# A change to a kernel

A Trainium2 kernel in raw Bass. Each change is traced through the code before it is run; then its result is given, and at the end why.

## The inputs

From the reference program:

~~~python
D_MODEL = 1024
BATCH = 1
SEQ = 512
DEPTH = 2
CTX_LEN = 256
GRID_W = 64
D_MIX = D_MODEL
W_ATTN = D_MIX // 4
W_FOURIER = D_MIX // 4
W_CONV = D_MIX // 4
W_POOL = D_MIX // 4
HEAD_DIM = 64
N_Q_HEADS = W_ATTN // HEAD_DIM
N_KV_HEADS = 2
Q_PER_KV = N_Q_HEADS // N_KV_HEADS
N_FOURIER_HEADS = 4
FOURIER_HEAD_DIM = W_FOURIER // N_FOURIER_HEADS
CONV_WIDTH = 31
POOL_WINDOWS = (2, 4, 8, 16)
POOL_GROUP = W_POOL // len(POOL_WINDOWS)
D_FF = -(-(8 * D_MODEL) // (3 * 256)) * 256
ROPE_THETA = 10000.0
Q_BLOCK = 128
EPS = 1e-6
ATTN_SCALE = HEAD_DIM ** -0.5
OFF_Q = 0
OFF_K = OFF_Q + N_Q_HEADS * HEAD_DIM
OFF_V = OFF_K + N_KV_HEADS * HEAD_DIM
OFF_F = OFF_V + N_KV_HEADS * HEAD_DIM
OFF_C = OFF_F + W_FOURIER
OFF_P = OFF_C + 2 * W_CONV
D_IN = OFF_P + W_POOL
RET_HEADS = 8
RET_DK = 64
RET_DV = 128
RET_CHUNK = 128
CONV_W = 1024
CONV_K = 3
MLA_HEADS = 8
MLA_NOPE = 128
MLA_ROPE = 64
MLA_DV = 128
Q_LORA = 384
KV_LORA = 256
ATTN_BLOCK = 128
ROPE_BASE = 10000.0
def setup_inputs(seed=0):
    out = dict(first_inputs(seed))
    for name, value in second_inputs(seed + 1).items():
        if name != "x":
            out[name + "_2"] = value
    return out
def setup_inputs(seed=0):
    import zlib
    import numpy as np
    out = dict(_drawn_inputs(seed))
    spreads = {}
    factors = {'g_norm1': 3.294,
     'q_norm_g': 8.0,
     'k_norm_g': 8.0,
     'conv_dw_b': 4.54,
     'conv_ln_g': 6.771,
     'conv_ln_b': 6.039,
     'pool_scale': 5.072,
     'post_norm_2': 3.716,
     'even_conv_b_2': 30.727,
     'ret_gn_2': 6.412,
     'q_a_norm_2': 8.0,
     'kv_a_norm_2': 4.925}
    for name, (base, spread) in spreads.items():
        noise = np.random.default_rng([zlib.crc32(name.encode()), seed]).standard_normal(out[name].shape)
        drawn = base * np.exp(spread * noise) if base else spread * noise
        out[name] = __import__('jax').numpy.asarray(drawn.astype(out[name].dtype))
    for name, factor in factors.items():
        out[name] = (out[name] * factor).astype(out[name].dtype)
    return out
~~~

## The kernel

This version passes the check below. Parts that the changes do not touch are left out, as marked.

~~~python
from contextlib import ExitStack
import numpy as np
import concourse.bass as bass
from concourse import mybir
F32 = mybir.dt.float32
F32R = mybir.dt.float32r
BF16 = mybir.dt.bfloat16
I32 = mybir.dt.int32
ALU = mybir.AluOpType
ACT = mybir.ActivationFunctionType
AX = mybir.AxisListType
P = 128
NX, NC = 512, 256
# ... lines 14 to 19 left out
RING = 4
SBUF_END = 229312
CONV = 31
HALO = CONV // 2
# ... lines 24 to 27 left out
ACC_AT = [0, NX + 2 * HALO]
# ... lines 29 to 33 left out
        self.name, self.kc, self.n, self.j0, self.at = name, kc, n, j0, at
# ... lines 35 to 49 left out
GEMM = {g.name: g for g in GEMMS}
# ... lines 51 to 84 left out
BANK, RANK = bank_table()
# ... lines 86 to 117 left out
        before = mod_before(k)
# ... lines 119 to 133 left out
TWO_FIRST = ("win0", "fin00", "oin")
THIRD = {GEMM[name].j0 + 2: name for name in TWO_FIRST}
# ... lines 136 to 148 left out
ORDER = ring_order()
# ... lines 150 to 190 left out
def chunk_base(l, i):
    return (28 if l else 0) + sum(len(pieces(pair)) for pair in pairs1(l)[:i])
def sum_column(l, i, qb, a):
    return 8 * sum(e < i for e in pair_ends(l)) + 2 * (pairs1(l)[i][1] % NX // P + qb) + a
def pair_ends(l):
    return {3: (0, 0, NX), 4: (0, NX, NC), 8: (2, 0, NX), 9: (2, NX, NC)} if l == 0 else {3: (0, 0, NX), 7: (2, 0, NX)}
# ... lines 197 to 218 stand in the diff
    for i in range(len(pairs1(l)) + 1):
        order += [s for s in BETWEEN[l].get((i, "a"), []) if s[0] in ("wf", "pool", "pointwise")]
        if i - 1 in ends:
            order.append(("end", i - 1))
        for c in range(3):
            order += [s for s in BETWEEN[l].get((i, c), []) if s[0] in ("wf", "pool", "pointwise")]
    return {what: k for k, what in enumerate(order)}
units2 = [(hp, qb) for hp in range(4) for qb in (0, 3, 1, 2)]
PT_AT = (0, 512, 896, 1152)
RET_STEPS = [((0, 0, 512),), ((1, 512, 384), (3, 896, 128)), ((2, 1024, 256),)]
QK_ORDER = (0, 4, 1, 5, 2, 6, 3, 7)
def mix_ops(l):
    return len(mix_order(l))
FOLDS = 6
TURN_OF = (0, 2, 1, 3)
SQUARE_AT = (1, 4, 5, 6, 7, 0, 2, 3)
SPLIT_LOW = ("fin00", "win1", "fin10", "eqk")
OPS, _at = {}, 0
for _name, _n in (("win0", 8), ("mix0", mix_ops(0)), ("fin00", 8), ("win1", 8), ("mix1", mix_ops(1)),
                  ("fin10", 8), ("eqk", 8), ("eg", 8), ("econv", 8), ("oin", 8), ("latent", 5), ("attn", 8), ("end", 0)):
    OPS[_name] = _at
    _at += _n
def build_program(nc, d):
    stack = ExitStack()
    with stack:
# ... lines 244 to 247 left out
        def sb(name, width, dt=F32):
# ... lines 249 to 255 left out
        XL = sb("operand_lo", DC * NT, F32R)[:, :].rearrange("p (c t) -> p c t", c=DC)
# ... lines 257 to 276 left out
        ident, ones = co("ident"), co("ones")
# ... lines 278 to 292 left out
        wf = smallw[:, 0:512].rearrange("p (k m) -> p k m", k=2)
# ... lines 294 to 296 left out
        W = [sb(f"work{s}", NT) for s in range(8)]
# ... lines 298 to 303 left out
        dft = [at("dft_x", 1024, F32, scratch_lo + 2 * NT * 4), at("dft_c", 512, F32, scratch_hi + 2 * NT * 4)]
        folds = W[7][:, :].rearrange("p (a t) -> p a t", a=2)
        LN = (glu[:, 0, :], glu[:, 1, :], W[6], W[6])
# ... lines 307 to 405 left out
        def ps(name, width):
            return stack.enter_context(nc.psum_tensor(name, [P, width], F32))
        F, S = ps("prod0", 1024), ps("prod1", 2048)
        G = [F, S[:, 0:1024]]
        M0, M1, MM = S[:, 1024:2048], ps("misc1", 512), ps("misc2", 512)
        UB4 = M0[:, 0:HN], M0[:, 512:512 + HN], M1[:, 0:HN], MM[:, 0:HN]
        def sem(name):
            return stack.enter_context(nc.semaphore(name))
# ... lines 414 to 431 left out
        sq_ready, sq_used, sd_ready, rs_ready = sem("sq_ready"), sem("sq_used"), sem("sd_ready"), sem("rs_ready")
        square_ready, square_added = sem("square_ready"), sem("square_added")
        t_ready, operand, operand_lo, odd_lo = sem("t_ready"), sem("operand"), sem("operand_lo"), sem("odd_lo")
# ... lines 435 to 444 left out
        pair_scores, pair_negmax, pair_exp, pair_turned, pair_copied, pair_weighed = (
            sem("pair_scores"), sem("pair_negmax"), sem("pair_exp"), sem("pair_turned"), sem("pair_copied"),
# ... lines 447 to 455 left out
        ln_sum, ln_centered, ln_scaled, ln_act, pool_ready = (
            sem("ln_sum"), sem("ln_centered"), sem("ln_scaled"), sem("ln_act"), sem("pool_ready"))
# ... lines 458 to 524 left out
        def _(sp):
            sp.dma_start(par[:, :], d["par"]).then_inc(par_landed, 16)
            for s in range(4):
                sp.dma_start(X[:, 2 * s:2 * s + 2, :], d["xt"][:, 2 * s:2 * s + 2, :]).then_inc(x_landed[s], 16)
            def slot(r):
                if r < RING:
                    return
                kind, i = ORDER[r - RING]
                if kind == "panel" and i in HALVED:
# ... lines 534 to 536 left out
                    sp.wait_ge(w_lo, 3 * u + 2 + odd)
                    sp.wait_ge(sum_lo, 4 * u + (1 if odd else 4))
                elif kind == "panel":
                    sp.wait_ge(lo_ready, NTH[i])
                else:
                    sp.wait_ge(mod_step, mods_done(i))
            def load_mod(k):
                r = PLACE["mod", k]
                slot(r)
                sp.dma_start(ring[r % RING][:, 0:DC * P], d["wmod"][k - MOD_PE]).then_inc(ring_landed[r % RING], 16)
            def load_panel(j):
                r, g = PLACE["panel", j], next(g for g in GEMMS if j < g.j0 + g.n)
                slot(r)
                sp.dma_start(ring[r % RING][:, 0:g.kc * P], d[f"w{g.kc}"][g.at + j - g.j0]).then_inc(ring_landed[r % RING], 16)
            def load_own_mod(k):
                own = (k - MOD_RING) % 4 if k < MOD_WOUT else MOD_AT[k - MOD_WOUT][1]
                if k > MOD_WOUT:
                    if mod_before(k) is not None:
                        sp.wait_ge(mod_step, mods_done(mod_before(k)))
                    if own == 5:
                        sp.wait_ge(sum_lo, 4 * UNITS)
                    elif own == 6 and k >= MOD_LATE:
                        sp.wait_ge(panel_done, NTH[GEMM["fin10"].j0 + 2])
                    elif own == 6:
                        q = next(q for q in range(4) if MOD_AT[k - MOD_WOUT][0] <= last(f"fout0{q}"))
                        sp.wait_ge(h_lo, CHUNKS[0, q] + QUARTER[q])
                    elif k == MOD_NEXT + 1:
                        sp.wait_ge(rope_done, 8)
                elif k == MOD_WOUT:
                    sp.wait_ge(rope_done, 4)
                elif k >= MOD_RING + 4:
                    sp.wait_ge(mod_step, mods_done(k - 4))
                sp.dma_start(modw[own][:, :], d["wmod"][k - MOD_PE]).then_inc(modw_landed[own], 16)
            def load_pair(c):
                if c > 5:
                    sp.wait_ge(shift_used, 2 * (c - 6) + 1)
                sp.dma_start(mod_pair[(0, 1, 2, 3, 4, 5, 0, 2)[c]][:, :], d["wpair"][c]).then_inc(pair_landed[c], 16)
            def swap(k, chunk, tile):
                wait(sp, rope_done, k - 1)
                step, by = (2, 1) if k < 8 else (1, 32)
                for half in range(2 if k < 8 else P // by):
                    to, of = half, half ^ 1
                    rows = (lambda h: slice(h, P, 2)) if k < 8 else (lambda h: slice(by * h, by * h + by))
                    sp.dma_start(tile[rows(to)], chunk[rows(of)]).then_inc(swapped[k % 2], 16)
            def swaps_after(j):
                for l in range(2):
                    for c in {12: (2,), 13: (3,), 14: (4, 5)}.get(j - GEMM[f"win{l}"].j0, ()):
                        sp.wait_ge(qk_normed, 4 * l + c - 1)
# ... lines 585 to 604 left out
            for kind, j in ORDER[2:]:
                if kind == "mod":
# ... lines 607 to 610 left out
                if j == 3:
                    sp.wait_ge(shift_used, 6)
                    sp.dma_start(silu_c[:, :], d["c"]).then_inc(c_landed, 16)
                for l in range(2):
                    if j == GEMM[f"wout{l}"].j0 + 1:
                        sp.wait_ge(panel_done, NTH[last(f"win{l}")])
                        sp.dma_start(dft[0][:, :], d["dftx"]).then_inc(dft_landed[0], 16)
                        if l == 0:
                            sp.dma_start(dft[1][:, :], d["dftc"]).then_inc(dft_landed[1], 16)
                if j == GEMM["wout0"].j0 + 3:
                    sp.wait_ge(operand_lo, OPS["mix0"] + mix_order(0)["pool", 1, 0] + 1)
                    for own in range(MOD_RING, MOD_RING + 4):
                        load_own_mod(own)
                elif GEMM["wout0"].j0 + 3 < j < GEMM["wout0"].j0 + 8:
                    for k in range(2):
                        own += 1
                        load_own_mod(own)
                for k in MOD_LOADS.get(j, []):
                    load_own_mod(k)
            for b in range(NX // P):
                for h in range(2):
                    sp.wait_ge(token_out, 2 * b + h + 1)
                    sp.dma_start(d["out"][:, b, NX * h:NX * h + NX], token_resid(h, b)).then_inc(out_landed, 16)
            sp.wait_ge(out_landed, 16 * 2 * (NX // P))
        @block.gpsimd
        def _(pool):
            def odd_lows(name):
                width = NT if name == "fin00" else NX
                for c in range(1, DC, 2):
                    pool.wait_ge(operand, OPS[name] + c + 1)
# ... lines 641 to 656 left out
            def fold_blocks(l):
                u, done, q = PR[:, 0:2, :], FOLDS * l, 2 * P
                pool.wait_ge(bank_free[BANK[GEMM[f"win{l}"].j0 + 9]], RANK[GEMM[f"win{l}"].j0 + 9])
                pool.wait_ge(bank_free[BANK[GEMM[f"win{l}"].j0 + 10]], RANK[GEMM[f"win{l}"].j0 + 10])
# ... lines 661 to 687 left out
        def _(pe):
# ... lines 689 to 710 left out
            def big(name, high, low, width, ready=0, after=None, hidden=None, begin=0, panels=None):
                g = GEMM[name]
                def first_ready(k):
# ... lines 714 to 717 left out
                    else:
                        wait(pe, operand_lo, ready + k + 1)
# ... lines 720 to 766 left out
            def sum_squares(nchunks, width, sq_tiles, by_head=False, total=None, out=None, gap=0):
                out = MM if out is None else out
                h, nb = (2, width // P) if by_head else (1, width // P)
                sel = co("half") if by_head else ones[:, 0:1]
                wait(pe, sd_ready, n["inst"])
                if total is not None:
                    n["added"] += DC - 1
                    pe.wait_ge(square_added, n["added"])
                for c in range(nchunks):
                    if total is None:
                        n["direct"] += 1
                        pe.wait_ge(sq_ready, n["direct"])
                    square = sq_tiles[n["sq"] % 2] if total is None else total
                    for tb in range(nb):
                        t = tb * P + (gap if tb > 3 else 0)
                        mm = pe.matmul(out[:, h * tb:h * tb + h], square[:, t:t + P], sel,
                                       start=(c == 0 and tb == 0), stop=(c == nchunks - 1 and tb == nb - 1),
                                       skip_group_check=True)
                    mm.then_inc(sq_used, 1)
                    n["sq"] += 1
                n["inst"] += 1
# ... lines 788 to 790 left out
            def spread_roots(width, sq_tiles, free=None):
                pe.wait_ge(rs_ready, n["spread"] + 1)
                if free is not None:
                    free()
                r = sq_tiles[2 + n["spread"] % 2]
# ... lines 796 to 841 left out
            def attention():
                def scores(i):
                    hp, qb = units2[i]
                    nk = P * (qb + 1)
                    wait(pe, exp_done, 2 * (i - 1))
                    for a in range(2):
                        pe.matmul(unit_bank(i, a)[:, 0:nk], QN[:, 2 * hp + a, P * qb:P * qb + P], KN[:, 2 * hp + a, 0:nk],
                                  start=True, stop=False)
                    for a in range(2):
                        part = slice(64 * a, 64 * a + 64)
                        mm = pe.matmul(unit_bank(i, a)[:, 0:nk], QR[part, 2 * hp + qb // 2, P * (qb % 2):P * (qb % 2) + P],
                                       kr[part, 0:nk], start=False, stop=True)
                    mm.then_inc(scores_ready, 1)
# ... lines 855 to 862 left out
                def weigh(hp):
                    for a in range(2):
                        pe.wait_ge(probsT_copied, 2 * (4 * hp + 3) + a + 1)
                        wait(pe, gated, 2 * (hp - 1) + a + 1 if hp else 0)
                        for kb in range(4):
                            mm = pe.matmul((M1, MM)[a][:, kb * P:NX], VO[:, kb, (2 * hp + a) * P:(2 * hp + a + 1) * P],
                                           dprobsT[a][:, PT_AT[kb]:PT_AT[kb] + NX - P * kb], start=(kb == 0), stop=(kb == 3))
                        mm.then_inc(pv_done, 1)
                def oout(q, blocks):
                    h, j = q // 4, GEMM["oout"].j0 + q
                    pe.wait_ge(lo_ready, NTH[j])
                    for b in blocks:
                        for i in range(2):
                            k = 2 * (q % 4) + i
                            pe.wait_ge(operand_lo, OPS["attn"] + k + 1)
# ... lines 878 to 906 left out
            def mixers(l):
                width, segs = tok(l)
                g, pairs, ends, order = GEMM[f"win{l}"], pairs1(l), pair_ends(l), mix_order(l)
                ops, before, nb, fb = OPS[f"mix{l}"], 10 * l, width // P, 6 * l
                def ended(i):
                    return 4 * l + sorted(ends).index(i) + 1
                reader = [(bank_free[0], RANK[g.j0 + 12])] * 2
                def claim(*banks):
                    for b in banks:
                        pe.wait_ge(*reader[b])
# ... lines 917 to 926 left out
                def between(i, c):
                    for step in BETWEEN[l].get((i, c), []):
                        kind = step[0]
                        if kind == "panel":
                            _, p, first, stop = step
                            panel(f"win{l}", p, xh, xl, win_width(l, p), first, stop)
                        elif kind == "ft":
                            tb = step[1]
# ... lines 935 to 938 left out
                            pe.wait_ge(folded, FOLDS * l + (4 if tb < 4 else 6))
# ... lines 940 to 949 left out
                            reader[tb % 2] = (ft_copied, fb + tb + 1)
                        elif kind == "dft":
                            _, s, a = step
                            claim(a)
                            pe.wait_ge(ft_copied, fb + nb)
                            pe.wait_ge(dft_landed[s], 16 * (l + 1))
                            for i in range((4, 2)[s]):
                                tb, r = (4 + i, i) if s else (i, TURN_OF[i])
                                for q in range(2):
                                    mm = pe.matmul(F[:, 512 * a + r * P:512 * a + r * P + P],
                                                   ftok[:, tb * 512 + a * 256 + q * P:tb * 512 + a * 256 + (q + 1) * P],
                                                   dft[s][:, (2 * r + q) * P:(2 * r + q + 1) * P], start=(q == 0), stop=(q == 1))
                            mm.then_inc(dft_used, 1)
# ... lines 963 to 979 stand in the diff
                            o, r = 512 * step[1], LN[2 + n["spread"] % 2]
                            for tb in range(nb):
                                t = o + tb * P + (ACC_AT[1] - NX if tb > 3 else 0)
                                mm = pe.transpose(F[:, t:t + P], r[:, tb * P:(tb + 1) * P], ident)
                            mm.then_inc(rb_ready, 1)
                            n["spread"] += 1
                            for a in (0, 1) if l == 0 else (step[1],):
                                reader[a] = (ln_scaled, l + 1)
                        elif kind == "wf":
                            _, m, b = step
                            pe.wait_ge(fy_copied, 4 + 2 * l)
                            product(kind, m, b, lambda k: wf[:, k, m * P:(m + 1) * P],
                                    lambda k, s: PR[:, k, segs[s][0]:segs[s][0] + segs[s][1]], 2)
                        elif kind == "pointwise":
                            _, m, b = step
# ... lines 995 to 997 left out
                        elif kind == "pool":
                            _, m, b = step
                            pe.wait_ge(pool_ready, 2 * (l + 1))
                            product(kind, m, b, lambda k: wpl[:, m, :], lambda k, s: pp[:, m, PP_AT[s]:PP_AT[s] + segs[s][1]], 1)
                def scores(i):
                    h, q0, nq, k0, nk = pairs[i]
                    wait(pe, pair_exp, 2 * (before + i))
                    for qb in range(nq):
                        for c0 in range(0, nk, NX):
                            cn = min(NX, nk - c0)
                            for a in range(2):
                                rows, o = slice(64 * a, 64 * a + 64), 1024 * a + nk * qb + c0
                                mm = pe.matmul(S[:, o:o + cn], PR[rows, 2 + h // 2, q0 + P * qb:q0 + P * qb + P],
                                               PR[rows, 4 + h // 2, k0 + c0:k0 + c0 + cn], start=True, stop=True)
                    mm.then_inc(pair_scores, 1)
                def turn_probs(i, c):
                    at = chunk_base(l, i) + c
                    qb, first = pieces(pairs[i])[c]
                    if c == 0:
# ... lines 1017 to 1022 stand in the diff
                        mm = pe.transpose(M1[:, q * P:(q + 1) * P], W[2 * (i % 2) + q % 2][:, t:t + P], ident)
                    mm.then_inc(pair_turned, 1)
                def weigh(i, c):
                    h, q0, nq, k0, nk = pairs[i]
                    at = chunk_base(l, i) + c
                    qb, first = pieces(pairs[i])[c]
                    pe.wait_ge(pair_copied, at + 1)
                    if c == 0 and i - 1 in ends:
                        pe.wait_ge(weighed_scaled, ended(i - 1))
                    for q in range(4):
                        kb, a, t = k0 // P + first + q // 2, q % 2, q0 % NX + P * qb
                        mm = pe.matmul(MM[64 * a:64 * a + 64, t:t + P],
                                       vtok[:, kb * P + 64 * (h // 2):kb * P + 64 * (h // 2) + 64],
                                       probs_t[at % 3][:, q * P:(q + 1) * P], start=(first == 0 and q < 2),
                                       stop=(first == nk // P - 2 and q > 1))
                    mm.then_inc(pair_weighed, 1)
                def turn_inverse(i):
                    pe.wait_ge(inverse_spread, ended(i))
                    pe.wait_ge(pair_copied, chunk_base(l, i + 1))
                    for b in range(ends[i][2] // P):
                        mm = pe.transpose(M1[:, b * P:(b + 1) * P], shares[ended(i) % 2][:, b * P:(b + 1) * P], ident)
                    mm.then_inc(inverse_turned, 1)
                def wout(p, first, stop):
                    def ready(k):
                        if k in (0, 1):
                            pe.wait_ge(operand_lo, ops + mix_ops(l) - (0 if k else 2 - l))
                    if first == 0 and p == 0:
                        claim(0)
                    panel(f"wout{l}", p, xh, xl, width, first, stop, WOUT_ORDER, ready)
                freed(pe, g.j0 + 10)
                pe.wait_ge(rope_done, n["rope"])
                pe.wait_ge(turn_copied, n["turn"])
# ... lines 1055 to 1072 stand in the diff
                wout(1, 3, 8)
            def modulate(c):
                bank = (M1, MM)[c % 2]
                wait(pe, mod_read, c - 1)
                pe.wait_ge(pair_landed[c], 16)
# ... lines 1078 to 1089 left out
            def first_panels(p, k):
                panel("win0", p, xh, xl, NT, k, k + 1, ready=lambda k: pe.wait_ge(operand_lo, k + 1))
# ... lines 1092 to 1158 left out
            def ret_scores_step(pair, step):
# ... lines 1160 to 1162 left out
                if step == 1 and pair == 0:
                    pe.wait_ge(sd_ready, n["inst"])
# ... lines 1165 to 1223 left out
            def turn_resid(p):
# ... lines 1225 to 1227 left out
                if h == 0:
                    pe.wait_ge(operand_lo, OPS["latent"] + 5)
                    pe.wait_ge(rope_done, n["rope"])
                    pe.wait_ge(sd_ready, n["inst"])
# ... lines 1232 to 1267 left out
        def _(act):
            n = dict(sq=0, added=0, inst=0, mp=0, t=0, turn=0, fy=0)
            eps = co("eps")
            def high(j):
                if j < NPANEL and j not in HALVED:
                    w = KC_OF[j] * P
                    landed(act, ("panel", j))
                    nc.scalar.activation(whi_of(j)[:, 0:w], ring[PLACE["panel", j] % RING][:, 0:w], ACT.Copy).then_inc(hi_ready, 1)
            def stage(name, evac=None, after=None, norm_follows=False, panels=None):
                g = GEMM[name]
                for p in panels or range(g.n):
# ... lines 1279 to 1285 left out
                    elif name in BEFORE_AHEAD and p >= g.n - 3:
# ... lines 1287 to 1290 left out
                        if p == g.n - 2:
                            high(j + 4)
# ... lines 1293 to 1297 left out
                    elif norm_follows and p >= g.n - 2:
                        after(p)
                        if p == g.n - 2:
                            high(j + 2)
                    elif name == "oq" and p > 8:
                        if p == 9:
                            high(j + 2)
# ... lines 1305 to 1311 stand in the diff
            def shift_parts(name):
                act.wait_ge(factor_ready, AHEAD.index(name) + 1)
                nc.scalar.activation(XH[:, :, NX:NX + 2], shift_columns(name), ACT.Copy).then_inc(shift_high, 1)
            def plain_part(name, c):
                nc.scalar.activation(XH[:, c, 0:NX], X[:, c, 0:NX], ACT.Copy, scale=factor(name, c)).then_inc(plain_high, 1)
            def norm_behind(name, width):
                g = GEMM[name]
                nc.scalar.activation(scrap[:, 0:1], eps, ACT.Sqrt)
                high(g.j0 + 3)
                root(width, 1024)
                act.wait_ge(rb_ready, n["inst"])
# ... lines 1323 to 1403 left out
            def rms(sources, width, Wt, ready):
                for c, src in enumerate(sources):
                    ready(c)
                    wait(act, sq_used, n["sq"] - 1)
                    nc.scalar.activation(Wt[n["sq"] % 2][:, 0:width], src, ACT.Square).then_inc(sq_ready, 1)
                    n["sq"] += 1
            def square(c, src, width, tile, total, ready):
# ... lines 1411 to 1416 left out
            def root(width, dim, heads=1, source=None, load=False):
                source = MM if source is None else source
                if load:
                    nc.scalar.activation(scrap[:, 0:1], eps, ACT.Sqrt)
                act.wait_ge(sq_used, n["sq"])
                wait(act, rs_ready, n["inst"] - 1)
                k, a = heads * width // P, 12 * (n["inst"] % 2)
                nc.scalar.activation(rootT[:, a:a + k], source[:, 0:k], ACT.Sqrt, bias=eps,
                                     scale=1.0 / dim).then_inc(sd_ready, 1)
                n["inst"] += 1
            def mod_copy(c):
                act.wait_ge(shift_used, c + 1)
                wait(act, mod_picked, c - 1)
                nc.scalar.activation(mod_rows[c % 2][:, :], (M1, MM)[c % 2][:, 0:256], ACT.Copy).then_inc(mod_copied, 1)
            def norm_mod(l, which, width):
# ... lines 1432 to 1444 left out
                for c in range(0, DC if name == "fin00" else 0, 2):
                    act.wait_ge(operand_lo, OPS[name] + c + 2)
# ... lines 1447 to 1483 left out
            def attention():
# ... lines 1485 to 1493 left out
                def copies(i):
                    hp, qb = units2[i]
                    for a in range(2):
# ... lines 1497 to 1499 left out
                        for kb in range(0, qb + 1, 2):
                            o, nb = PT_AT[kb] + P * (qb - kb), min(2, qb + 1 - kb)
# ... lines 1502 to 1528 left out
            def mixers(l, win_out):
                width, segs = tok(l)
                pairs, ends, nb, fb, before = pairs1(l), pair_ends(l), width // P, 6 * l, 10 * l
# ... lines 1532 to 1534 left out
                def between(i, c):
                    for step in BETWEEN[l].get((i, c), []):
                        kind = step[0]
                        if kind == "panel" and step[3] == DC:
                            stage(f"win{l}", win_out, panels=(step[1],))
                        elif kind == "ft":
                            tb = step[1]
                            act.wait_ge(ft_ready, fb + tb + 1)
                            nc.scalar.activation(ftok[:, tb * 512:(tb + 1) * 512], F[:, 512 * (tb % 2):512 * (tb % 2) + 512],
                                                 ACT.Copy).then_inc(ft_copied, 1)
                        elif kind == "dft":
                            _, s, a = step
                            t0, tn = segs[s]
                            n["fy"] += 1
                            act.wait_ge(dft_used, n["fy"])
                            nc.scalar.activation(PR[:, a, t0:t0 + tn].rearrange("p (m r) -> p m r", m=P),
                                                 F[:, 512 * a:512 * a + tn].rearrange("p (r m) -> p m r", m=P),
                                                 ACT.Copy).then_inc(fy_copied, 1)
# ... lines 1553 to 1560 stand in the diff
                                nc.scalar.activation(acc[:, a, 0:wide], acc[:, a, 0:wide], ACT.Silu, scale=pa(f"lng{l}")[:, a:a + 1],
                                                     bias=pa(f"lnb{l}")[:, a:a + 1]).then_inc(ln_act, 1)
                        elif kind in ("wf", "pointwise", "pool"):
                            _, m, b = step
                            k = {"wf": 2, "pointwise": 4, "pool": 6}[kind] + m
                            mix_out(F[:, 512 * b:512 * b + width], XH[:, k, 0:width],
                                    pa(f"psc{l}")[:, m:m + 1] if kind == "pool" else None)
                def exps(i):
                    _, _, nq, _, nk = pairs[i]
                    if i > 1:
                        act.wait_ge(pair_turned, chunk_base(l, i - 1))
# ... lines 1572 to 1579 left out
                def end(i):
                    if i in ends:
                        h, q0, qn = ends[i]
                        act.wait_ge(weighed_scaled, ended(i))
                        nc.scalar.activation(XH[:, h // 2, q0:q0 + qn], shares[ended(i) % 2][:, 0:qn], ACT.Copy).then_inc(operand, 1)
                def spread_inverse(i):
                    if i in ends:
                        k, at = ends[i][2] // 64, 8 * (ended(i) - 1 - 4 * l)
                        act.wait_ge(inverse_ready, ended(i))
                        nc.scalar.activation(shares[ended(i) % 2][:, 0:64 * k].rearrange("p (k f) -> p k f", k=k),
                                             inverse[:, at:at + k].unsqueeze(2).broadcast_to([P, k, 64]), ACT.Copy).then_inc(inverse_spread, 1)
                def copy_share(i):
                    if i in ends:
                        act.wait_ge(inverse_turned, ended(i))
                        nc.scalar.activation(shares[ended(i) % 2][:, 0:ends[i][2]], M1[:, 0:ends[i][2]],
# ... lines 1595 to 1600 stand in the diff
                        if c == len(pieces(pairs[i])) - 1:
                            spread_inverse(i)
                        act.wait_ge(pair_turned, at + 1)
                        wait(act, pair_weighed, at - 2)
                        nc.scalar.activation(probs_t[at % 3][:, :], M1[:, :], ACT.Copy).then_inc(pair_copied, 1)
                        if c == 0:
                            end(i - 1)
                        between(i, c)
                    if i + 1 < len(pairs):
                        exps(i + 1)
                    copy_share(i)
                end(len(pairs) - 1)
# ... lines 1613 to 1624 left out
            for l in range(2):
# ... lines 1626 to 1685 left out
                for q in range(4):
                    g = GEMM[f"fin{l}{q}"]
                    def silu(p, src, free, g=g):
# ... lines 1689 to 1750 left out
            def head_copy(h):
# ... lines 1752 to 1754 left out
                nc.scalar.activation(RT[:, h, :], M1[:, 0:NX], ACT.Copy).then_inc(ret_copied, 1)
            def head_square(h):
                rms([RT[:, h, :]], NX, W, lambda _: act.wait_ge(ret_copied, h + 1))
# ... lines 1758 to 1832 left out
            act.wait_ge(operand_lo, OPS["latent"] + 5)
# ... lines 1834 to 1875 left out
        def _(dve):
# ... lines 1877 to 1888 left out
            def invert_roots(width, Wt, heads=1, via=None):
                dve.wait_ge(sd_ready, n["inst"] + 1)
# ... lines 1891 to 1893 left out
                wait(dve, rb_ready, n["inst"] - 1)
                link(nc.vector.reciprocal(r, sd))
                nc.vector.tensor_copy(Wt[2 + n["inst"] % 2][:, 0:width].rearrange("p (k f) -> p k f", k=k),
                                      r.unsqueeze(2).broadcast_to([P, k, P // heads])).then_inc(rs_ready, 1)
                n["inst"] += 1
            def inverted(width):
                n["spread"] += 1
                dve.wait_ge(rb_ready, n["spread"])
# ... lines 1902 to 1911 left out
            def low_operand(dst, src, hi, scale=None):
# ... lines 1913 to 1917 left out
                ins.then_inc(operand_lo, 1)
# ... lines 1919 to 1927 left out
            def first_norm():
                def low(c):
# ... lines 1930 to 1934 left out
                    ins.then_inc(operand_lo, 1)
                invert_roots(NT, W)
                for c in range(DC):
# ... lines 1938 to 1940 left out
                    if c >= 4:
                        dve.wait_ge(operand_lo, c - 3)
# ... lines 1943 to 1952 left out
            def norm_mod(l, which, width):
# ... lines 1954 to 1957 left out
                def low(c):
# ... lines 1959 to 1964 left out
                    ins.then_inc(operand_lo, 2)
                for c in range(DC):
                    if c >= 4 and c % 2:
                        dve.wait_ge(odd_lo, odds + (c - 4) // 2 + 1)
                    elif c >= 4:
                        dve.wait_ge(operand_lo, ops + c - 2)
# ... lines 1971 to 1985 left out
            def norm_behind(name, first_out, second_out):
# ... lines 1987 to 1989 left out
                def low(c):
# ... lines 1991 to 1996 left out
                    ins.then_inc(operand_lo, 2)
                for c in range(DC):
                    if c >= 4 and c % 2:
                        dve.wait_ge(odd_lo, odds + (c - 4) // 2 + 1)
                    elif c >= 4:
                        dve.wait_ge(operand_lo, ops + c - 2)
# ... lines 2003 to 2021 left out
            def norm_plain(sources, gain, Wt, high, low):
                r = invert(NX, Wt)
                for c in range(len(sources) + 1):
                    if c < len(sources):
                        if c >= 2:
                            dve.wait_ge(operand_lo, n["op"])
# ... lines 2028 to 2129 left out
            def weight_sums(q, u):
                A11, _, A21, A22 = raw(q, u)
# ... lines 2132 to 2138 left out
            def last_weight_sum(q, u):
                _, A12, _, _ = raw(q, u)
# ... lines 2141 to 2143 left out
            def sum_low(q, i):
                u, idx = units_of(q)[0] + i // 7, i % 7
                _, A12, A21, _ = raw(q, u)
# ... lines 2147 to 2150 left out
            def halves(q):
                a, b, c, d = UB4
                for u in units_of(q):
# ... lines 2154 to 2158 left out
                    def hidden(order, silu, value, gate, half):
                        dve.wait_ge(unit_silu, 2 * u + silu)
# ... lines 2161 to 2206 left out
            def attention():
# ... lines 2208 to 2226 left out
                def gate(hp):
                    for a in range(2):
                        h = 2 * hp + a
                        dve.wait_ge(pv_done, h + 1)
                        nc.vector.tensor_tensor(SG[:, h, :], (M1, MM)[a][:, 0:NX], SG[:, h, :], ALU.mult).then_inc(gated, 1)
# ... lines 2232 to 2246 left out
            def mixers(l, beside, behind):
                width, segs = tok(l)
                pairs, ends, before = pairs1(l), pair_ends(l), 10 * l
                wide = ACC_W if l == 0 else NX
                def between(i, c):
                    for step in BETWEEN[l].get((i, c), []):
                        kind = step[0]
                        if kind == "mean":
                            dve.wait_ge(ln_sum, l + 1)
                            for a in range(2):
# ... lines 2257 to 2263 stand in the diff
                            for a in range(2):
                                ins = nc.vector.tensor_tensor(acc[:, a, 0:wide], acc[:, a, 0:wide],
                                                              F[:, 512 * step[1]:512 * step[1] + wide], ALU.mult)
                            ins.then_inc(ln_scaled, 1)
                        elif kind in ("wf", "pointwise", "pool"):
                            _, m, b = step
                            k = {"wf": 2, "pointwise": 4, "pool": 6}[kind] + m
                            low_operand(XL[:, k, 0:width], F[:, 512 * b:512 * b + width], XH[:, k, 0:width],
                                        pa(f"psc{l}")[:, m:m + 1] if kind == "pool" else None)
                def tops(i):
                    _, _, nq, _, nk = pairs[i]
# ... lines 2275 to 2281 left out
                def invert_sums(i):
                    if i in ends:
                        at = 8 * (ended(i) - 1 - 4 * l)
                        dve.wait_ge(pair_exp, 2 * (before + i) + 2)
                        nc.vector.reciprocal(inverse[:, at:at + ends[i][2] // 64], sums[:, at:at + ends[i][2] // 64]).then_inc(inverse_ready, 1)
                def scale_weighed(i):
                    if i in ends:
                        share = shares[ended(i) % 2][:, 0:ends[i][2]]
                        dve.wait_ge(share_copied, ended(i))
                        dve.wait_ge(pair_weighed, chunk_base(l, i + 1))
                        nc.vector.tensor_tensor(share, MM[:, 0:ends[i][2]], share, ALU.mult).then_inc(weighed_scaled, 1)
                def end(i):
                    if i in ends:
                        h, q0, qn = ends[i]
                        dve.wait_ge(weighed_scaled, ended(i))
# ... lines 2297 to 2302 stand in the diff
                    between(i, "a")
                    scale_weighed(i - 1)
                    end(i - 1)
                    beside(i)
                    for c in range(3):
                        between(i, c)
                    behind(i)
                scale_weighed(len(pairs) - 1)
                end(len(pairs) - 1)
# ... lines 2312 to 2323 left out
            for l in range(2):
# ... lines 2325 to 2355 left out
                def conv_taps(stop, alone=(13, 10)[l]):
                    while n["tap"] < stop:
                        t = n["tap"] - alone
                        if t < 0:
                            conv_tap(0, n["tap"])
                        elif t < 2 * (CONV - alone):
                            conv_tap(t % 2, alone * (1 - t % 2) + t // 2)
                        else:
                            conv_tap(1, n["tap"] - CONV)
                        n["tap"] += 1
# ... lines 2366 to 2434 left out
                        a = PP_AT[s]
                        ins = nc.vector.scalar_tensor_tensor(pp[:, c, a:a + tn], pB[:, a:a + tn], co("invw")[:, c:c + 1],
                                                             pp[:, c, a:a + tn], ALU.mult, ALU.subtract)
                    ins.then_inc(pool_ready, 1)
                def beside(i, l=l):
# ... lines 2440 to 2446 stand in the diff
                    if l == 0 and 2 <= i <= 8 and i != 3:
                        ring_mod(MOD_PE + 3 + i)
                    elif l == 1 and i < 7:
                        own_mod(MOD_NEXT + i)
                mixers(l, beside, behind)
                if l == 0:
                    dve.wait_ge(mod_step, mods_done(MOD_RING - 1))
                def beside_wout(p, g=GEMM[f"wout{l}"]):
# ... lines 2455 to 2552 left out
            for p in range(8):
# ... lines 2554 to 2558 left out
                if p > 1:
                    dve.wait_ge(operand_lo, n["op"] - 1)
# ... lines 2561 to 2572 left out
            for p in range(g.n):
# ... lines 2574 to 2577 left out
                if u == 0:
                    dve.wait_ge(operand_lo, ops + i)
# ... lines 2580 to 2705 left out
def constants():
# ... lines 2707 to 2714 left out
    win = np.array([2, 4, 8, 16])[np.stack([i // 64, 2 + i // 64], axis=1)]
# ... lines 2716 to 2788 left out
~~~

## The check

Each version is built for the chip and then run in the instruction-level simulator with its race detector on. The run must end, and the outputs must be finite and agree with the reference within bounds. A version can fail by a data race, a semaphore race, a deadlock, NaN or inf, wrong values, a read of memory that it has not written, or a refusal by the build. The simulator fills memory that was never written with NaN and refuses most reads of bytes that still belong to an earlier tile.

## Change 1, to the kernel above

~~~diff
--- before.py
+++ after.py
@@ -197,22 +197,24 @@
 BETWEEN = ({
     (0, "a"): [("panel", 12, 0, 5)], (0, 0): [("panel", 12, 5, 6)], (0, 1): [("panel", 12, 6, 7)], (0, 2): [("panel", 12, 7, 8)],
     (1, "a"): [("ft", 0), ("ft", 1), ("ft", 2), ("ft", 3)], (1, 0): [("ft", 4)], (1, 1): [("ft", 5)],
-    (2, "a"): [("dft", 0, 0)], (2, 1): [("dft", 0, 1)],
+    (2, "a"): [("dft", 0, 0)], (2, 0): [("weights",)], (2, 1): [("dft", 0, 1)],
     (3, "a"): [("dft", 1, 0)], (3, 1): [("dft", 1, 1)],
-    (4, 1): [("mean", 0)],
-    (5, "a"): [("square",)], (5, 0): [("wf", 0, 0)], (5, 2): [("sum", 0)],
-    (6, "a"): [("wf", 1, 0)], (6, 1): [("spread", 0)],
-    (7, "a"): [("silu",), ("pool", 0, 0)], (7, 1): [("pool", 1, 0)],
+    (4, "a"): [("pool", 0, 0)], (4, 1): [("mean", 0)],
+    (5, 0): [("square",), ("wf", 0, 0)],
+    (6, "r"): [("root",)], (6, "a"): [("sum", 0), ("pool", 1, 0), ("sum", 1)], (6, 1): [("spread", 0)],
+    (7, 1): [("silu",)], (7, 2): [("wf", 1, 0)],
     (8, "a"): [("pointwise", 0, 0)], (8, 1): [("pointwise", 1, 0)],
 }, {
     (0, "a"): [("panel", 12, 0, 5)], (0, 0): [("panel", 12, 5, 6)], (0, 1): [("panel", 12, 6, 7)], (0, 2): [("panel", 12, 7, 8)],
     (1, "a"): [("ft", 0), ("ft", 1)], (1, 0): [("ft", 2)], (1, 1): [("ft", 3)],
-    (2, "a"): [("dft", 0, 0)], (2, 1): [("dft", 0, 1)],
-    (3, 2): [("mean", 0)],
-    (4, "a"): [("square",), ("wf", 0, 1)], (4, 0): [("sum", 0)],
-    (5, "a"): [("wf", 1, 1)], (5, 0): [("spread", 0)], (5, 1): [("pool", 0, 1)],
-    (6, "a"): [("silu",), ("pool", 1, 1)], (6, 0): [("pointwise", 0, 0)], (6, 1): [("pointwise", 1, 1)],
+    (2, "a"): [("dft", 0, 0)], (2, 0): [("weights",)], (2, 1): [("dft", 0, 1)],
+    (3, 1): [("pool", 0, 1)], (3, 2): [("mean", 0)],
+    (4, 0): [("square",), ("wf", 0, 1)],
+    (5, "r"): [("root",)], (5, "a"): [("sum", 0), ("wf", 1, 1), ("sum", 1)], (5, 1): [("spread", 0)],
+    (6, 0): [("silu",)], (6, 1): [("pool", 1, 1)], (6, 2): [("pointwise", 0, 0)],
+    (7, "a"): [("pointwise", 1, 1)],
 })
+LAST_PARTS = ((0, 3, 5, 7), (0, 2, 4, 6, 7))
 WOUT_ORDER = (0, 2, 3, 4, 5, 6, 7, 1)
 def mix_order(l):
     order, ends = [], pair_ends(l)
@@ -963,17 +965,27 @@
                             n["fy"] += 1
                             reader[a] = (fy_copied, n["fy"])
                         elif kind == "mean":
-                            claim(0, 1)
+                            claim(*(0, 1)[:2 - l])
                             pe.wait_ge(conv_tick, 2 * CONV * (l + 1))
                             for a in range(2):
                                 for t0, tn in ((0, NX), (NX, ACC_W - NX))[:2 - l]:
                                     mm = pe.matmul(F[:, t0:t0 + tn], ones, acc[:, a, t0:t0 + tn], start=(a == 0), stop=(a == 1))
                             mm.then_inc(ln_sum, 1)
-                            reader[0] = reader[1] = (ln_centered, l + 1)
+                            for b in (0, 1)[:2 - l]:
+                                reader[b] = (ln_centered, l + 1)
                         elif kind == "sum":
-                            claim(step[1])
-                            sum_squares(2, width, LN, out=F[:, 512 * step[1]:512 * step[1] + 8], gap=ACC_AT[1] - NX)
-                            reader[step[1]] = (sd_ready, n["inst"])
+                            _, a = step
+                            if a == 0:
+                                pe.wait_ge(pair_copied, chunk_base(l, i))
+                            n["direct"] += 1
+                            pe.wait_ge(sq_ready, n["direct"])
+                            for tb in range(nb):
+                                t = tb * P + (ACC_AT[1] - NX if tb > 3 else 0)
+                                mm = pe.matmul(M1[:, tb:tb + 1], LN[n["sq"] % 2][:, t:t + P], ones[:, 0:1],
+                                               start=(a == 0 and tb == 0), stop=(a == 1 and tb == nb - 1), skip_group_check=True)
+                            mm.then_inc(sq_used, 1)
+                            n["sq"] += 1
+                            n["inst"] += a
                         elif kind == "spread":
                             pe.wait_ge(rs_ready, n["spread"] + 1)
                             claim(*((0, 1) if l == 0 else (step[1],)))
@@ -1017,6 +1029,8 @@
                         pe.wait_ge(pair_exp, 2 * (before + i) + 2)
                     if c == 0 and i - 1 in ends:
                         pe.wait_ge(share_copied, ended(i - 1))
+                    if c == 0 and (i, "r") in BETWEEN[l]:
+                        pe.wait_ge(sd_ready, n["inst"])
                     wait(pe, pair_copied, at)
                     for q in range(4):
                         t = qb * pairs[i][4] + (first + q // 2) * P
@@ -1055,18 +1069,22 @@
                 scores(0)
                 for i in range(len(pairs)):
                     between(i, "a")
-                    if i + 1 < len(pairs):
+                    if i + 1 == len(pairs):
+                        wout(0, *LAST_PARTS[l][0:2])
+                    elif i - 1 in ends:
                         scores(i + 1)
-                    else:
-                        wout(0, 0, 7)
                     for c in range(len(pieces(pairs[i]))):
                         turn_probs(i, c)
+                        if c == 0 and i + 1 < len(pairs) and i - 1 not in ends:
+                            scores(i + 1)
                         if c:
                             weigh(i, c - 1)
                         between(i, c)
+                        if i + 1 == len(pairs):
+                            wout(0, *LAST_PARTS[l][c + 1:c + 3])
+                    weigh(i, c)
                     if i in ends:
                         turn_inverse(i)
-                    weigh(i, c)
                 pe.wait_ge(pair_exp, 2 * (before + len(pairs)))
                 wout(1, 0, 3)
                 wout(0, 7, 8)
@@ -1305,7 +1323,7 @@
                         high(j + 3)
                         after(p)
                     else:
-                        if j + 2 not in THIRD:
+                        if j + 2 not in THIRD and not (name[:3] == "win" and p == g.n - 1):
                             high(j + 2)
                         if after is not None:
                             after(p)
@@ -1553,8 +1571,10 @@
                         elif kind == "square":
                             act.wait_ge(ln_centered, l + 1)
                             rms([acc[:, a, 0:wide] for a in range(2)], wide, LN, lambda a: None)
-                        elif kind == "sum":
-                            root(width, 256, source=F[:, 512 * step[1]:512 * step[1] + 8])
+                        elif kind == "root":
+                            root(width, 256, source=M1)
+                        elif kind == "weights":
+                            high(GEMM[f"wout{l}"].j0 + 1)
                         elif kind == "silu":
                             act.wait_ge(ln_scaled, l + 1)
                             for a in range(2):
@@ -1595,6 +1615,7 @@
                                              ACT.Copy).then_inc(share_copied, 1)
                 exps(0)
                 for i in range(len(pairs)):
+                    between(i, "r")
                     between(i, "a")
                     for c in range(len(pieces(pairs[i]))):
                         at = chunk_base(l, i) + c
@@ -2257,7 +2278,7 @@
                                 ins = nc.vector.scalar_tensor_tensor(acc[:, a, 0:wide], F[:, 0:wide], -1.0 / 256, acc[:, a, 0:wide],
                                                                      ALU.mult, ALU.add)
                             ins.then_inc(ln_centered, 1)
-                        elif kind == "sum":
+                        elif kind == "root":
                             invert_roots(width, LN)
                         elif kind == "spread":
                             inverted(width)
@@ -2297,6 +2318,7 @@
                         low_operand(XL[:, h // 2, q0:q0 + qn], shares[ended(i) % 2][:, 0:qn], XH[:, h // 2, q0:q0 + qn])
                 tops(0)
                 for i in range(len(pairs)):
+                    between(i, "r")
                     invert_sums(i)
                     if i + 1 < len(pairs):
                         tops(i + 1)
@@ -2440,7 +2462,7 @@
                     for c, part in (((0, 0),), ((0, 1), (1, 0)), ((1, 1),))[i] if i < 3 else ():
                         pooling(c, part)
                     if i < 4:
-                        conv_taps(((49, 53, 58, 62), (54, 58, 62, 62))[l][i])
+                        conv_taps(((55, 57, 59, 62), (54, 58, 62, 62))[l][i])
                     if l == 0 and i == 4:
                         ring_mod(MOD_PE + 6)
                 def behind(i, l=l):
~~~

### Trace

1. Hunks in order.
 - `BETWEEN`: moves the pool, wf, square, sum, silu and pointwise steps, and adds "r" slots and `("weights",)`. `LAST_PARTS` is new.
 - PE "mean" claims bank 0 only for l=1. PE "sum" is rewritten into M1, one step per half.
 - `turn_probs` gains a wait on `sd_ready`.
 - The PE main loop moves `scores(i+1)`, cuts `wout(0,..)` into parts, and puts the last `weigh` before `turn_inverse`.
 - ACT `stage` skips `high(j+2)` at the last win panel. The "sum" root becomes "root" on M1, "weights" calls `high(wout.j0+1)`, and `between(i,"r")` is added.
 - DVE: "root" replaces "sum", `between(i,"r")` is added, and the l=0 tap schedule changes.

2. Do all slots exist on every engine? The loops of PE and ACT run over `len(pieces(pairs[i]))`, while DVE runs c in 0..2. With 10 pairs and 28 chunks in l=0, pairs 0-3 and 5-8 (768 keys) have 3 pieces, and pairs 4 and 9 have 2: 24+4=28. The new l=0 keys (2,0), (4,1), (5,0), (6,1), (7,1), (7,2) all fit. The l=1 keys (3,1), (3,2), (6,2) need 3 pieces, and (0,2) already carries a panel part there. "r" runs on ACT and DVE only, and "root" has no PE work. This closes.

3. `LAST_PARTS`. For l=0, pair 9: `wout(0,0,3)`, c=0 gives (3,5), c=1 gives (5,7), then `wout(0,7,8)`. For l=1, pair 7: (0,2), (2,4), (4,6), (6,7), then (7,8). Each of the eight positions is covered once.

4. Does the single `operand_lo` wait cover k=2..7? `mix_order(0)` becomes pool0, end3, end4, wf0, pool1, wf1, pointwise0, pointwise1, end8, end9: ten entries. Position 0 waits for `ops+10-2`, which covers all but end8 and end9, and these fill chunk 1 only. Chunk 1 is position 7 and waits for all ten. l=1: pool0, end3, wf0, wf1, pool1, pointwise0, pointwise1, end7; the wait is `ops+7`, so only end7 is outside it. `end(i-1)` runs after "a" on ACT and DVE, as in `mix_order`. Counts agree.

5. Can the l=1 wait in `wout(0,0,2)` cycle? PE has issued pointwise 1 in `between(7,"a")` before it. ACT reaches (7,"a") after `exps(7)`, whose scores PE issued at i=6 after `turn_probs(6,0)`. DVE passes `invert_sums(7)` on the same exps, then writes the low part. Neither needs a turn of pair 7. For l=0 the wait needs operands only up to pair 8's slots. No cycle.

6. "sum" in M1. The earlier users of M1 are probability turns and inverse turns. `pe.wait_ge(pair_copied, chunk_base(l,i))` covers ACT's reads of every piece before pair i. Pair 5 (l=0) and pair 4 (l=1), the ones just before, are not ends, so no share copy is outstanding: the last such copy was awaited by `share_copied` at the next pair. Then a=0, tb=0 uses `start=True`, which the Trainium skill (PSUM page) describes as clearing the bits of the whole 2 KiB bank; columns 1..5 then overwrite, and a=1 adds. The pool or wf product between the two sums goes to F, so nothing clears M1 in between.

7. Who protects M1 until the root is read? ACT `root` waits for `sq_used` to reach `n["sq"]`, raised once by each sum. `turn_probs(6,0)` for l=0 and `(5,0)` for l=1 wait `sd_ready >= n["inst"]`, and `n["inst"] += a` has added one by then. The next M1 write follows the root. `sq_ready` advances twice in `rms`, and `n["direct"]` twice on PE; the parity of `n["sq"]` picks the same LN tile on both engines.

8. Does ACT blocking in "r" stop PE from reaching the sums? At l=0 i=6, PE needs pieces of pair 5 copied (earlier on ACT), `sq_ready` (ACT at (5,0)), and for the intervening pool1 product the bank reader of wf0 at (5,0), which ACT and DVE have behind them. At l=1 i=5 the intervening wf1 needs bank 1 after wf0 at (4,0). `exps(6)` or `exps(5)` is also issued before "r". DVE in "r" waits `sd_ready`, then goes on to `tops(i+1)`. All advance.

9. `scores(i+1)` after `turn_probs(i,0)`: the turn needs exps(i), which rest on scores(i) and `tops(i)` from the previous trip. `tops(i+1)` on DVE waits meanwhile, and ACT's copy of piece 0 needs the turn and earlier weighs (`pair_weighed`), which PE has already issued. After an end pair, scores come first, so DVE can pass `tops` and reach `scale_weighed(i-1)`, which `weigh(i,0)` awaits. No cycle.

10. Last `weigh` before `turn_inverse`: weigh needs `pair_copied`, and the inverse turn needs `inverse_spread`, issued by ACT before the last piece's turn is awaited. M1 is free after `chunk_base(l,i+1)` copies. `scale_weighed` still waits for every weigh.

11. Banks in l=1: pool0 at (3,1) in bank 1, mean at (3,2) in bank 0, 512 columns. Spread claims bank 0, whose reader is `ln_centered`; pointwise0 claims it after `ln_scaled`. pointwise1 stays in bank 1 while `wout` panel 0 claims bank 0. In l=0 spread claims both and wf1 at (7,2) follows `ln_scaled`. Silu waits `ln_scaled`, raised at (6,1) or (5,1), before it.

12. Earlier pool writes: XH/XL chunk 6 at (4,"a") and (3,1), and chunk 7 at (6,"a") in l=0. Could scratch tiles lie there? The base addresses are left out. The dft tables are finished: the last dft on PE is (3,1) in l=0 and (2,1) in l=1, before the product in PE order. `pool_ready` is complete after DVE `beside(2)`. SP's wait uses `mix_order(0)["pool",1,0]`, now index 4, so it tracks the move and falls earlier than before. Whether glu or acc overlaps chunk 6 cannot be seen.

13. `high(wout.j0+1)` moved from panel 12 to (2,0). With 13 win panels, j+2 is wout.j0+1; the order of `hi_ready` increments is unchanged, as the next is `high(wout.j0+2)` in the wout stage. Does something before (2,0) need it? ACT reaches (2,0) only after ft, which needs `folded` from gpsimd. If the queue that makes that panel's low part stands before `fold_blocks`, there is a cycle. Those lines are left out. `fold_blocks` waits only for panels 9 and 10 and for its own folds. SP loads the dft table at wout.j0+1, whose slot waits on the item four places back, not on this panel. No printed line closes a cycle.

14. Taps: 55, 57, 59, 62 rise and end at 62, so `conv_tick` reaches 62 before the mean at (4,1).

15. Weighing: counts, banks and order close in the printed code. The riskiest new access is the sum in M1, closed by `pair_copied` before and `sd_ready` after. The residue is a hang through the delayed high part, or an overlap of scratch with chunk 6. The forecast is a pass.

Verdict before the run: it passes the check (chance of passing: 77 in 100).

### Result

The version failed with a data race.

~~~text
RaceCondition: Single-core race (core 0)
READ(proj_69) without proper synchronization with prior op WRITE(modw0_94) that updates modw_landed0 to 16, but this READ only waited on modw_landed0 >= 0. The prior op is SDMA packets on HWDGE queue of SP (qSPDynamicHW) engines 0,1,2,3,4,5,6,7,8,9,10,11,12,13,14,15 (#53 on engine 0).
Prior Instruction I-305 :  SP DMACopy wait:S[operand_lo]>=13 out=[dt.float32@modw0_94_set:[[1024, 128], [1, 1024]]] in=[dt.float32@in_wmod_set+1572864:[[1024, 128], [1, 1024]]] queue=qSPDynamicHW mode=Copy oob_is_err=True cce_op=AluOpType.bypass single_packet=False ant_dge_precooked=True  update:S[modw_landed0]+=16
Current Instruction I-3142 :  PE Matmult wait:S[ln_scaled]>=1 out=[dt.float32@prod0_set:[[1024, 128], [1, 512]]] in=[dt.float32@proj_69_set:[[4608, 128], [1, 512]], dt.float32@smallw_74_set+128:[[2048, 128], [1, 128]]] start_tensor_calc=True stop_tensor_calc=False tile_size=(128, 128) tile_position=(0, 0) 
~~~

## Trying a fix

The PE matmul I-3142 reads `proj_69` with the second half of `wf`: it is the `("wf", 1, 0)` product. SP's I-305 loads `modw0_94` over bytes that this product reads, after waiting only for `operand_lo>=13`. That wait is `OPS["mix0"] + mix_order(0)["pool", 1, 0] + 1`, now 8+4+1: pool 0, end 3, end 4 and wf 0 precede pool 1. Before the change, wf 1 at (6,"a") also preceded pool 1, so the wait covered its read. The change moves wf 1 to (7, 2), index 5. The load must wait for that product's low part: 8+5+1=14. DVE writes it after PE's product, and it follows pool 1, so both readers are covered. Moving only SP's wait keeps the new schedule. No other printed wait names a mix position that moved past a reader.

~~~diff
--- before.py
+++ after.py
@@ -621,5 +621,5 @@
                             sp.dma_start(dft[1][:, :], d["dftc"]).then_inc(dft_landed[1], 16)
                 if j == GEMM["wout0"].j0 + 3:
-                    sp.wait_ge(operand_lo, OPS["mix0"] + mix_order(0)["pool", 1, 0] + 1)
+                    sp.wait_ge(operand_lo, OPS["mix0"] + mix_order(0)["wf", 1, 0] + 1)
                     for own in range(MOD_RING, MOD_RING + 4):
                         load_own_mod(own)
~~~

The four own loads now start at count 14, after wf 1 has read `proj_69` and its low part is written. The old wait at (7, 1) already needed DVE past `beside(7)`; the new one needs only slot (7, 2) of the same trip, and no printed step there waits on these loads, so a cycle is unlikely. The remaining risk is a second race or a hang behind the moved high part or scores, resting on left-out lines. Chance of passing: 80 in 100.

The patched version passed the check.

The run confirms that waiting for wf 1 removes the race and brings no hang; it was not run on a chip. The patch cures the fault and gives up only the loads' earlier start.

## Why change 1 failed

The rule, from the message and the code: a load must wait until every compute instruction that reads the bytes it overwrites has finished. Before the change SP's threshold was 8+5+1 = 14.

On a chip nothing orders this DMA with the later matmul, so new weights can replace the operand of wf 1. The Trainium skill (architecture overview) calls unsynchronised access to the same memory a real hazard. Harm is likely; not run.

The trace in hindsight. Step 12 went wrong. It quoted the index 4 and said that SP's wait "tracks the move and falls earlier than before", then treated this as harmless. It looked at the dft tables, `pool_ready` and chunk 6, never at which reads the wait protected.

Step 4 already listed wf1 after pool1. Setting the old order beside it shows wf 1 as the one product that crossed from before the wait to after it. The printed product for wf reads `PR`, and SP then issues `load_own_mod(own)` for four buffers. That was enough to suspect an overwrite, though the shared address itself is not printed.

Step 15's claim that the order closes did not hold: SP's wait no longer covered wf 1. It named the M1 sum as the riskiest access; the endangered one was the delayed read of `PR`. Its hang and chunk 6 doubts are not what the run reported, and the patched version leaves both places unchanged. The counts in steps 3, 4 and 14 hold on recount.

To carry over. When a schedule is reordered, find each wait in other queues whose threshold names one operation of it, and recompute old and new values. Check that every reader the wait used to cover still comes before the named operation, or is ordered before the load in another way.
